# A change to a kernel

A Trainium2 kernel in raw Bass. Each change is traced through the code before it is run; then its result is given, and at the end why.

## The inputs

From the reference program:

~~~python
D_MODEL = 2048
BATCH = 1
SEQ = 512
DEPTH = 1
DEC_BATCH = 8
DEC_SEQ = 1
PAST_LEN = 4096
PAGE_SIZE = 128
GROUP_WIDTH = D_MODEL // 4
SSD_WIDTH = GROUP_WIDTH
SSD_HEAD_DIM = 64
SSD_HEADS = SSD_WIDTH // SSD_HEAD_DIM
SSD_GROUPS = 2
SSD_STATE = 64
SSD_CONV = 4
SSD_CHUNK = 128
XBC_WIDTH = SSD_WIDTH + 2 * SSD_GROUPS * SSD_STATE
S5_WIDTH = GROUP_WIDTH
S5_CH = 16
S5_GROUPS = S5_WIDTH // S5_CH
S5_STATE = 64
SC_WIDTH = GROUP_WIDTH
SC_CONV = 3
POOL_WIDTH = GROUP_WIDTH
POOL_WINDOWS = (2, 4, 8, 16)
POOL_GROUP = POOL_WIDTH // len(POOL_WINDOWS)
POOL_HIST = max(POOL_WINDOWS) - 1
N_MEM = 256
XA_HEADS = 4
XA_HEAD_DIM = D_MODEL // XA_HEADS
D_FF = 4 * D_MODEL
EPS = 1e-6
IN_SPLIT_SIZES = (SSD_WIDTH, XBC_WIDTH, SSD_HEADS, S5_WIDTH, SC_WIDTH, SC_WIDTH, SC_WIDTH, POOL_WIDTH)
IN_WIDTH = sum(IN_SPLIT_SIZES)
kernel_name = 'hymba_ssd_s5_conv_pool_step'
~~~

The reference program's inputs, by name, type and shape:

~~~text
x_prompt: float32 [1, 512, 2048]
x_sample: float32 [8, 1, 2048]
mem_prompt: float32 [1, 256, 2048]
state_ssd_conv: float32 [1, 8, 3, 768]
state_ssd: float32 [1, 8, 8, 64, 64]
state_s5_re: float32 [1, 8, 32, 64]
state_s5_im: float32 [1, 8, 32, 64]
state_sconv: float32 [1, 8, 2, 512]
state_pool: float32 [1, 8, 15, 512]
cache_mem_k: float32 [1, 8, 256, 4, 512]
cache_mem_v: float32 [1, 8, 256, 4, 512]
norm_mix_g: float32 [1, 2048]
w_in: float32 [1, 2048, 3848]
ssd_conv_w: float32 [1, 4, 768]
ssd_conv_b: float32 [1, 768]
ssd_dt_bias: float32 [1, 8]
ssd_a_log: float32 [1, 8]
ssd_d: float32 [1, 8]
s5_lam_re: float32 [1, 32, 64]
s5_lam_im: float32 [1, 32, 64]
s5_log_dt: float32 [1, 32]
s5_b_re: float32 [1, 32, 64, 16]
s5_b_im: float32 [1, 32, 64, 16]
s5_c_re: float32 [1, 32, 16, 64]
s5_c_im: float32 [1, 32, 16, 64]
s5_d: float32 [1, 512]
s5_w_glu: float32 [1, 512, 512]
s5_b_glu: float32 [1, 512]
sc_conv_w: float32 [1, 3, 512]
pool_w: float32 [1, 4, 128, 128]
pool_scale: float32 [1, 512]
mix_out_g: float32 [1, 2048]
w_out: float32 [1, 2048, 2048]
norm_xa_g: float32 [1, 2048]
norm_mem_g: float32 [1, 2048]
w_q: float32 [1, 2048, 2048]
w_k: float32 [1, 2048, 2048]
w_v: float32 [1, 2048, 2048]
w_o: float32 [1, 2048, 2048]
norm_mlp_g: float32 [1, 2048]
w_up: float32 [1, 2048, 8192]
w_down: float32 [1, 8192, 2048]
final_norm_g: float32 [2048]
~~~

## The kernel

This version passes the check below. Parts that the changes do not touch are left out, as marked.

~~~python
from contextlib import ExitStack
import numpy as np
import concourse.bass as bass
from concourse import mybir
from concourse.alu_op_type import AluOpType as ALU
F32 = mybir.dt.float32
F32R = mybir.dt.float32r
ACT = mybir.ActivationFunctionType
AX = mybir.AxisListType
P = 128
D = 2048
KT = D // P
SEQ = 512
NS = 8
TOK = SEQ + NS
HALF = TOK // 2
# ... lines 17 to 19 left out
DFF = 4 * D
# ... lines 21 to 24 left out
NC = SEQ // CH
NST = 16
XAH = 4
# ... lines 28 to 30 left out
PH = 15
# ... lines 32 to 39 stand in the diff
PI2_C = float(2 * np.pi - PI2_A - PI2_B)
# ... lines 41 to 43 left out
FIRST = (0, 2, 1, 3)
# ... lines 45 to 63 left out
    return c
class Steps:
    def __init__(self, eng, own):
        self.eng, self.own, self.n, self.loop_i, self.per = eng, own, {}, [], {}
    def __call__(self, ins, sem=None):
        sem = sem or self.own
# ... lines 70 to 82 stand in the diff
    pass
def build(nc, io, consts_ap, outs):
    xscr = nc.dram_tensor("xscr", [P, KT, TOK], F32, kind="Internal").ap()
    uscr = nc.dram_tensor("uscr", [IN_W, TOK], F32, kind="Internal").ap()
# ... lines 87 to 91 left out
    R_H = base
    R_A = R_H + KT * TOK * 4
    R_B = R_A + 2 * KT * TOK * 4
    R_W = R_B + 2 * KT * TOK * 4
    R_S = R_W + 10 * 4096
    here = {"at": R_S}
    def at(name, shape, off, dt=F32):
        return nc.alloc_sbuf_tensor_at(name, shape, dt, offset=off)
# ... lines 100 to 108 left out
    with ctx:
        def sem(name):
            return ctx.enter_context(nc.semaphore(name))
# ... lines 112 to 114 left out
        LO = KT * TOK * 4
# ... lines 116 to 121 left out
        q = at("q", [P, KT, TOK], R_A)
        oh = at("oh", [P, KT, TOK], R_B, F32R)
# ... lines 124 to 131 stand in the diff
        xnat = at("xnat", [P, 5, D], R_B)
        mnat = at("mnat", [P, 2, D], R_B + 40960)
# ... lines 134 to 144 left out
        sm = at("sm", [P, 24, NST], R_B + 12288)
# ... lines 146 to 152 left out
        BU = R_B + 32768
# ... lines 154 to 162 left out
        tb = at("tb", [P, NC, P], R_A + 33152)
# ... lines 164 to 178 left out
        pu = at("pu", [P, 2, PH + TOK + 1], BU + 8320)
# ... lines 180 to 188 left out
        zt = at("zt", [P, 2, TOK], BU + 21440)
# ... lines 190 to 200 left out
        ones = small("ones", [P, P])
        causal = small("causal", [P, P])
        mks = small("mks", [P, 112])
# ... lines 204 to 206 left out
        scw = small("scw", [P, 4, 3])
# ... lines 208 to 216 stand in the diff
        dwl = small("dwl", [P, KT, NH], F32R)
# ... lines 218 to 229 left out
        hsq = at("hsq", [P, TOK], here["at"])
# ... lines 231 to 234 left out
        lin = ctx.enter_context(nc.psum_tensor("lin", [P, 4, 512], F32))
        aux = ctx.enter_context(nc.psum_tensor("aux", [P, 4, 512], F32))
        s = Signals()
        s.cst_in = sem("cst_in")
        s.gain_in = sem("gain_in")
        s.gmix_in = sem("gmix_in")
        s.par_in = sem("par_in")
        s.x_in0 = sem("x_in0")
# ... lines 243 to 249 stand in the diff
        s.xs_st = sem("xs_st")
        s.raw0 = sem("raw0")
        s.raw1 = sem("raw1")
        s.w_hi = sem("w_hi")
        s.w_lo = sem("w_lo")
        s.pe_unit = sem("pe_unit")
        s.tile_free = sem("tile_free")
# ... lines 257 to 260 left out
        s.sq_done = sem("sq_done")
        s.ss_done = sem("ss_done")
        s.stat_mm = sem("stat_mm")
        s.inv_done = sem("inv_done")
# ... lines 265 to 300 left out
        s.pl_ev = sem("pl_ev")
# ... lines 302 to 313 stand in the diff
        s.dt_ask = sem("dt_ask")
        s.dt_act = sem("dt_act")
# ... lines 316 to 323 stand in the diff
        s.sm_ev = sem("sm_ev")
# ... lines 325 to 378 left out
        s.spv = sem("spv")
# ... lines 380 to 388 stand in the diff
        s.pe_own = sem("pe_own")
        s.act_own = sem("act_own")
# ... lines 391 to 403 stand in the diff
        def flat(t):
            return t[:].rearrange("p k n -> p (k n)")
        def lin_tile(b):
            return lin[:, 2 * b:2 * b + 2, 0:HALF]
        def kp(w):
# ... lines 409 to 414 stand in the diff
        block = ctx.enter_context(nc.Block())
        @block.sync
        def _(sp):
            def load_tokens(c):
# ... lines 419 to 425 stand in the diff
                    sp.wait_ge(s.w_lo, pos - 1)
                slot = FIRST[pos]
                sp.dma_start(raw[:, pos % 2, :].rearrange("p (k n) -> p k n", n=P),
                             kp(io["w_in"])[:, 8 * (slot % 2):8 * (slot % 2) + 8,
                                            C_U5 + P * (slot // 2):C_U5 + P * (slot // 2) + P]).then_inc(raw_rdy[pos % 2], 16)
            def load(T, slot, src, shape):
                sp.wait_ge(s.w_hi, 4 * T + (slot - 1))
                sp.wait_ge(s.w_lo, 4 * T + (slot - 1))
                dst = raw[:, slot % 2, :].rearrange("p (k n) -> p k n", n=shape)
                sp.dma_start(dst, src).then_inc(raw_rdy[slot % 2], 16)
            def load_pair(T, w, col, k0=0, turned=0):
                load_slots(T, w, col, range(4), k0, turned)
            def load_slots(T, w, col, slots, k0=0, turned=0):
                for slot in slots:
                    load(T, slot, kp(w)[:, bass.ds(k0 + 8 * ((slot + turned) % 2), 8), bass.ds(col + P * (slot // 2), P)], P)
            def dma(out, in_, sm):
                sp.dma_start(out, in_).then_inc(sm, 16)
# ... lines 443 to 481 left out
            def load_piece(hd, i):
# ... lines 483 to 492 left out
                src = io["cache_k" if kv == 0 else "cache_v"][b].rearrange("(m p) n -> p m n", p=P)
# ... lines 494 to 497 left out
            for hd in range(XAH):
# ... lines 499 to 516 left out
                elif hd == XAH - 2:
                    load_pair(T_O, io["w_o"], 0)
                for i in range(12, 16):
# ... lines 520 to 530 stand in the diff
                dma(outs["y_prompt"].rearrange("(t p) n -> p t n", p=P)[:, :, w], ynat[:, 0:4, w], s.out_st)
                dma(outs["y_sample"][:, w], ynat[0:NS, 4, w], s.out_st)
            sp.wait_ge(s.out_st, 16 * N_OUT)
        @block.gpsimd
        def _(pool):
            step = Steps(pool, s.pool_own)
            def lo_unit(T, slot):
                pool.wait_ge(s.w_hi, 4 * T + slot + 1)
# ... lines 539 to 566 left out
            for k in range(KT):
                pool.wait_ge(s.sq_done, k + 1)
# ... lines 569 to 575 left out
            for n in range(8, 52):
# ... lines 577 to 584 stand in the diff
            def hi_units(first, last, T0=T_KV):
                for g in range(first, last):
                    slot, n = g % 4, 4 * T0 + g
                    act.wait_ge(raw_rdy[slot % 2], 16 * (n // 2 + 1))
                    act.wait_ge(s.pe_unit, n - 3)
                    act.activation(whi[:, slot, :], raw[:, slot % 2, :], ACT.Copy).then_inc(s.w_hi, 1)
            def hi_first(pos):
                act.wait_ge(raw_rdy[pos % 2], 16 * (pos // 2 + 1))
                act.activation(whi[:, FIRST[pos], :], raw[:, pos % 2, :], ACT.Copy).then_inc(s.w_hi, 1)
            def hi_turn(T):
                hi_slots(T, range(4))
            def hi_slots(T, slots):
                for slot in slots:
                    act.wait_ge(raw_rdy[slot % 2], 32 * T + 16 * (slot // 2 + 1))
                    act.wait_ge(s.pe_unit, 4 * T + (slot - 3))
                    act.activation(whi[:, slot, :], raw[:, slot % 2, :], ACT.Copy).then_inc(s.w_hi, 1)
            def dma(out, in_, sm):
                act.dma_start(out, in_).then_inc(sm, 16)
# ... lines 603 to 611 stand in the diff
                    act.wait_ge(s.ss_done, n)
                act.activation(sqt[:], src, ACT.Square).then_inc(s.sq_done, 1)
            mov = {0: xh}
            act.wait_ge(s.gmix_in, 16)
            for k in range(KT):
                for pos in ((0, 1), (2,), (3,))[k] if k < 3 else ():
                    hi_first(pos)
                if k == 12:
                    act.wait_ge(s.par_in, 16 * N_PAR)
                    act.activation(dwh[:], dwt[:], ACT.Copy).then_inc(s.dt_hi, 1)
# ... lines 622 to 624 left out
            dma(xscr, xT[:], s.xs_st)
# ... lines 626 to 632 stand in the diff
            act.wait_ge(s.x_tr, KT)
            for i, g in enumerate(("s5_b_re", "s5_b_im")):
# ... lines 635 to 638 left out
            act.wait_ge(s.ss_done, KT)
# ... lines 640 to 666 left out
            def store_u(T):
                for t in (2 * T, 2 * T + 1):
                    act.wait_ge(s.tile_free, t + 1)
                    src = stg[:, t % 2, :] if t >= 6 else (sqt[:], ssq[:])[t % 2]
# ... lines 671 to 687 left out
            def load_short(i):
                for j, c0 in enumerate((C_C, C_HV, C_B)):
# ... lines 690 to 698 stand in the diff
            load_short(1)
# ... lines 700 to 821 left out
            for hd in range(NH):
                act.wait_ge(s.g_pre, hd + 1)
                act.activation(gm[:, hd % 2, :], gm[:, hd % 2, :], ACT.Exp).then_inc(s.g_exp, 1)
                if hd % 2 == 0:
                    i = hd // 2
# ... lines 827 to 833 stand in the diff
# ... lines 834 to 838 left out
            def mix_hi(k):
                act.activation(mixh[:, k, :], y[:, k, :], ACT.Copy).then_inc(s.split_hi, 1)
# ... lines 841 to 876 left out
            def residual_pair(m, n, t, mo, g):
                for i in range(2):
                    act.wait_ge(s.tile_free, t + (i + 1))
                    act.wait_ge(s.ss_done, n + i)
                    src = flat(h)[:, bass.ds(TOK * (m + i), TOK)]
                    act.activation(flat(mo)[:, bass.ds(TOK * (m + i), TOK)], src, ACT.Copy,
                                   scale=gains[:, g, bass.ds(m + i, 1)]).then_inc(s.split_hi, 1)
                    act.activation(sqt[:], src, ACT.Square).then_inc(s.sq_done, 1)
# ... lines 885 to 899 left out
            for hd in range(XAH):
                last = hd == XAH - 1
# ... lines 902 to 927 left out
            with act.Fori(0, 8) as p:
# ... lines 929 to 963 stand in the diff
                step(act.activation(ynat[:, 0:4, P * k:P * k + P],
                                    aux[:, 2 * (k % 2), :].rearrange("p (t n) -> p t n", t=4), ACT.Copy), s.f_nat)
# ... lines 966 to 969 left out
        def _(pe):
            step = Steps(pe, s.pe_own)
            def out_unit(T, i, half, t, hi, lo, ready, order):
                if half == 0 and not (isinstance(t, int) and t < 2):
                    pe.wait_ge(s.tile_free, t - 1)
                slot = 2 * i + half
                pe.wait_ge(s.w_lo, 4 * T + slot + 1)
                for n in range(8 * half, 8 * half + 8):
# ... lines 978 to 980 left out
                    wh = whi[:, slot, P * (k % 8):P * (k % 8) + P]
                    wl = wlo[:, slot, P * (k % 8):P * (k % 8) + P]
# ... lines 983 to 986 left out
                mm.then_inc(s.pe_unit, 1)
# ... lines 988 to 990 left out
            def pair(T, t, hi, lo, ready=None, order=range(KT)):
                out_tile(T, 0, t, hi, lo, ready, order)
                out_tile(T, 1, t + 1, hi, lo, ready, order)
# ... lines 994 to 1008 stand in the diff
                    for i in range(4):
                        pe.transpose(aux[:, b, P * i:P * i + P], xnat[:, i, P * k:P * k + P], idn[:])
                    pe.transpose(aux[:, b + 1, 0:NS], xnat[0:NS, 4, P * k:P * k + P], idn[0:NS, 0:NS]).then_inc(s.x_tr, 1)
                kk = k - 2
                if kk == 0:
                    pe.wait_ge(s.w_lo, 2)
                if kk == 8:
                    pe.wait_ge(s.w_lo, 4)
                if kk >= 0:
                    pe.wait_ge(s.split_lo, kk + 1)
                    for i in range(2):
                        slot = 2 * i + kk // 8
                        wh = whi[:, slot, P * (kk % 8):P * (kk % 8) + P]
                        wl = wlo[:, slot, P * (kk % 8):P * (kk % 8) + P]
                        for part, (w, m) in enumerate(((wh, xh), (wh, xl), (wl, xh))):
                            for f in range(2):
                                mm = pe.matmul(lin[:, 2 * i + f, 0:HALF], w, m[:, kk, HALF * f:HALF * f + HALF],
                                               start=(kk == 0 and part == 0), stop=(kk == KT - 1 and part == 2))
                        if kk == 7 and i == 0:
# ... lines 1028 to 1034 stand in the diff
                for n, (w, m) in enumerate(((dwh, xh), (dwh, xl), (dwl, xh))):
# ... lines 1036 to 1228 left out
            mm.then_inc(s.tm_tr, 1)
# ... lines 1230 to 1236 stand in the diff
                    mm = pe.matmul(aux[:, 2 + g, P * c:P * c + P], xc[r:r + 64, 4, CH * c:CH * c + CH],
# ... lines 1238 to 1241 left out
            for j in range(4):
# ... lines 1243 to 1246 left out
                else:
# ... lines 1248 to 1255 stand in the diff
                if i >= 1:
# ... lines 1257 to 1339 left out
            with pe.Fori(1, 8) as p:
                pair(p + T_O, 2 * p + O_O, oh, ol)
# ... lines 1342 to 1356 stand in the diff
                if k >= 2:
# ... lines 1358 to 1364 left out
        def _(v):
            step = Steps(v, s.dve_own)
            def tt(out, a, b, op, sm=None):
                step(v.tensor_tensor(out, a, b, op), sm)
# ... lines 1369 to 1373 left out
            def stt(out, a, sc, b, op0, op1, sm=None):
                step(v.scalar_tensor_tensor(out=out, in0=a, scalar=sc, in1=b, op0=op0, op1=op1), sm)
            def cp(out, a, sm=None):
                step(v.tensor_copy(out, a), sm)
# ... lines 1378 to 1398 left out
            def evict_u(t):
# ... lines 1400 to 1407 left out
                    out = stg[:, t % 2, :]
# ... lines 1409 to 1416 stand in the diff
# ... lines 1417 to 1618 left out
            v.wait_ge(s.tm_tr, 1)
# ... lines 1620 to 1627 stand in the diff
                   causal[:].unsqueeze(1).to_broadcast([P, NC, CH]), ALU.mult, s.sm_ev)
            short_conv(2)
            short_conv(3)
            for j in range(4):
                v.wait_ge(s.ea_act, j + 1)
                cp(decs[:, j, :], gm[:, j % 2, CH - 1:SEQ:CH])
# ... lines 1634 to 1640 stand in the diff
                n = PH + SEQ
                src, dst = u, a
                for d in range(i + 1):
                    sh, lo = 1 << d, PH - (w - (2 << d))
                    tt(dst[:, lo:n], src[:, lo:n], src[:, lo - sh:n - sh], ALU.add)
                    src, dst = dst, (b if dst is a else a)
# ... lines 1647 to 1772 left out
            def residual_pair(T, m, n, lo, g):
                for i in range(2):
                    v.wait_ge(s.pe_unit, 4 * T + (2 * i + 2))
                    w = bass.ds(TOK * (m + i), TOK)
                    ht = flat(h)[:, w]
                    tt(halves(ht), lin_tile(i), halves(ht), ALU.add, s.tile_free)
                    if lo is not None:
                        v.wait_ge(s.split_hi, n + (i + 1))
                        stt(flat(lo[0])[:, w], ht, gains[:, g, bass.ds(m + i, 1)], flat(lo[1])[:, w].bitcast(F32),
                            ALU.mult, ALU.subtract, s.split_lo)
                    if n is not None:
                        v.wait_ge(s.sq_done, (4 * KT if lo is None else 0) + n + (i + 1))
                        tt(ssq[:], ssq[:], sqt[:], ALU.add, s.ss_done)
# ... lines 1786 to 1863 left out
# ... lines 1864 to 1899 stand in the diff
                stt(h[:, k, :], h[:, k, :], gains[:, 5, k:k + 1], rB[:], ALU.mult, ALU.mult, s.f_ev)
# ... lines 1901 to 1914 left out
_SHORT = {"mem_prompt": "mem", "cache_mem_k": "cache_k", "cache_mem_v": "cache_v"}
# ... lines 1916 to 1925 left out
def kernel(**inputs):
# ... lines 1927 to 1929 left out
    arrays, io = {}, {}
    for name, shape in _IN.items():
        a = np.ascontiguousarray(inputs[name]).reshape(shape)
        arrays["in_" + name] = a
        io[_SHORT.get(name, name)] = nc.dram_tensor("in_" + name, shape, mybir.dt.from_np(a.dtype), kind="ExternalInput").ap()
# ... lines 1935 to 1940 left out
~~~

## The check

Each version is built for the chip and then run in the instruction-level simulator with its race detector on. The run must end, and the outputs must be finite and agree with the reference within bounds. A version can fail by a data race, a semaphore race, a deadlock, NaN or inf, wrong values, a read of memory that it has not written, or a refusal by the build. The simulator fills memory that was never written with NaN and refuses most reads of bytes that still belong to an earlier tile.

## Change 1, to the kernel above

~~~diff
--- before.py
+++ after.py
@@ -32,8 +32,13 @@
 C_Z, C_XBC, C_DT, C_U5, C_B, C_C, C_HV, C_POOL = 0, 512, 1280, 1288, 1800, 2312, 2824, 3336
 IN_W = 3848
 T_KV, T_OUT, T_Q, T_O, T_MLP = 15, 31, 39, 47, 55
-N_CHUNK = DFF // D
-T_END = T_MLP + 16 * N_CHUNK
+C_FF = 1024
+N_CHUNK = DFF // C_FF
+N_UP, N_DN = 4, 8
+U_MLP, U_C = 4 * T_MLP, 4 * N_UP + 7 * N_DN
+L_C = 4 * N_UP + 5 * N_DN
+F_C = 2 * N_UP + 3 * N_DN
+R_C = 32 * N_UP + 16 * (N_DN // 2)
 O_KV, O_OUT, O_Q, O_O, O_MLP = 30, 38, 54, 70, 86
 PI2_A = 6.28125
 PI2_B = float((np.float32(2 * np.pi - PI2_A).view(np.uint32) & np.uint32(0xFFFFE000)).view(np.float32))
@@ -70,13 +75,15 @@
         ins.then_inc(sem, 1)
         self.n[sem] = self.n.get(sem, 0) + 1
         at = self.n[sem]
-        for i, per in self.loop_i:
+        for i, per, _ in self.loop_i:
             at = i * per.get(sem, 0) + at
         self.eng.wait_ge(sem, at)
     def enter(self, i, per):
-        self.loop_i.append((i, {s: c for s, c in per}))
+        self.loop_i.append((i, {s: c for s, c in per}, dict(self.n)))
     def leave(self, turns):
-        _, per = self.loop_i.pop()
+        _, per, before = self.loop_i.pop()
+        for k, v in self.n.items():
+            assert v - before.get(k, 0) == per.get(k, 0), (k, v, before.get(k, 0), per.get(k, 0))
         for k, c in per.items():
             self.n[k] = self.n.get(k, 0) + c * (turns - 1)
 class Signals:
@@ -124,8 +131,11 @@
         ol = at("ol", [P, KT, TOK], R_B + LO, F32R)
         mh = at("mh", [P, KT, TOK], R_A, F32R)
         ml = at("ml", [P, KT, TOK], R_A + LO, F32R)
-        fh = at("fh", [P, KT, TOK], R_B, F32R)
-        fl = at("fl", [P, KT, TOK], R_B + LO, F32R)
+        fh = at("fh", [P, 7, 4, HALF], R_B, F32R)
+        fl = at("fl", [P, 7, 4, HALF], R_B + 7 * 4 * HALF * 4, F32R)
+        uu = at("uu", [P, 8, HALF], R_B + 2 * 7 * 4 * HALF * 4)
+        sqf = at("sqf", [P, 2, TOK], R_A)
+        ssf = at("ssf", [P, TOK], R_A + 2 * TOK * 4)
         raw = at("raw", [P, 2, 1024], R_W)
         whi = at("whi", [P, 4, 1024], R_W + 8192, F32R)
         wlo = at("wlo", [P, 4, 1024], R_W + 8192 + 16384, F32R)
@@ -208,9 +218,15 @@
         c4 = small("c4", [P, 4, 4])
         dtb = small("dtb", [NH, 4])
         rB = small("rB", [P, TOK])
+        W2 = here["at"]
+        rawb = at("rawb", [P, 2, 1024], W2)
+        s1 = at("s1", [P, 4, P], W2 + 8192)
+        s2 = at("s2", [P, 4, P], W2 + 10240)
+        ck = at("ck", [P, 3, HALF], W2 + 12288)
+        c_p1, c_p5, c_u2, c_u3 = ck[:, 0, :], ck[:, 1, :], ck[:, 2, :], uu[:, 7, :]
+        assert W2 + 12288 + 3 * HALF * 4 <= 229344
         ssq = small("ssq", [P, TOK])
         sqt = small("sqt", [P, TOK])
-        upr = at("upr", [P, TOK], here["at"])
         dtr = small("dtr", [NH, TOK])
         dwt = small("dwt", [P, KT, NH])
         dwh = small("dwh", [P, KT, NH], F32R)
@@ -243,7 +259,6 @@
         s.x_in1 = sem("x_in1")
         s.x_in2 = sem("x_in2")
         s.x_in3 = sem("x_in3")
-        s.x_in4 = sem("x_in4")
         s.mem_in = sem("mem_in")
         s.st_in = sem("st_in")
         s.s5_in = sem("s5_in")
@@ -302,12 +317,9 @@
         s.cv_in0 = sem("cv_in0")
         s.sc_in0 = sem("sc_in0")
         s.sc_in1 = sem("sc_in1")
-        s.pu0 = sem("pu0")
-        s.pu1 = sem("pu1")
-        s.z_in0 = sem("z_in0")
-        s.z_in1 = sem("z_in1")
+        s.pz_in0 = sem("pz_in0")
+        s.pz_in1 = sem("pz_in1")
         s.sel_in = sem("sel_in")
-        s.cst2_in = sem("cst2_in")
         s.cv_in1 = sem("cv_in1")
         s.cv_acc = sem("cv_acc")
         s.cv_act = sem("cv_act")
@@ -316,8 +328,6 @@
         s.dt_done = sem("dt_done")
         s.tm_tr = sem("tm_tr")
         s.tm_ev = sem("tm_ev")
-        s.tb_tr = sem("tb_tr")
-        s.tb_ev = sem("tb_ev")
         s.xt_tr = sem("xt_tr")
         s.xt_ev = sem("xt_ev")
         s.sc_mm = sem("sc_mm")
@@ -380,9 +390,14 @@
         s.po_ev = sem("po_ev")
         s.so_tr = sem("so_tr")
         s.so_ev = sem("so_ev")
-        s.up_sq = sem("up_sq")
         s.hid_hi = sem("hid_hi")
         s.hid_lo = sem("hid_lo")
+        s.rawb0 = sem("rawb0")
+        s.rawb1 = sem("rawb1")
+        s.w_sum = sem("w_sum")
+        s.w_lod = sem("w_lod")
+        s.c_cp = sem("c_cp")
+        s.up_u = sem("up_u")
         s.f_ev = sem("f_ev")
         s.f_tr = sem("f_tr")
         s.f_nat = sem("f_nat")
@@ -391,13 +406,13 @@
         s.dve_own = sem("dve_own")
         s.pool_own = sem("pool_own")
         raw_rdy = (s.raw0, s.raw1)
-        x_in = (s.x_in0, s.x_in1, s.x_in2, s.x_in3, s.x_in4)
+        rawb_rdy = (s.rawb0, s.rawb1)
+        x_in = (s.x_in0, s.x_in1, s.x_in2, s.x_in3)
         pj = (s.pj0, s.pj1)
         kv_out = (s.kv0, s.kv1)
         cv_in = (s.cv_in0, s.cv_in1)
         sc_in = (s.sc_in0, s.sc_in1)
-        pu_in = (s.pu0, s.pu1)
-        z_in = (s.z_in0, s.z_in1)
+        pz_in = (s.pz_in0, s.pz_in1)
         pc_in = (s.pc0, s.pc1, s.pc2, s.pc3)
         def halves(t):
             return t.rearrange("p (a b) -> p a b", a=2)
@@ -409,6 +424,26 @@
             return w.rearrange("(k p) n -> p k n", p=P)
         def copied(k):
             return k + 1 + (k + 1) // 4
+        def blocks(buf):
+            k1, k2 = (buf[:, k, :].rearrange("p (k n) -> p k n", k=4) for k in range(2))
+            return k1[:, :, 0:P], k2[:, :, 0:P], k1[:, :, P:2 * P], k2[:, :, P:2 * P]
+        def sources(buf):
+            a11, a12, a21, a22 = blocks(buf)
+            return a11, s1[:], s2[:], a11, a21, a12, a22
+        def slot7(t, i):
+            return t[:, i // 2, 512 * (i % 2):512 * (i % 2) + 512]
+        def quad(t):
+            return t.rearrange("p (k n) -> p k n", k=4)
+        raws = (raw, rawb)
+        def banks(par):
+            return ((lin[:, 0, 0:HALF], lin[:, 1, 0:HALF], lin[:, 2, 0:HALF]) if par == 0 else
+                    (lin[:, 3, 0:HALF], aux[:, 0, 0:HALF], aux[:, 1, 0:HALF]))
+        def hcol(m, f):
+            return flat(h)[:, bass.ds(TOK * m + HALF * f, HALF)]
+        def up_n(c, p, slot):
+            return U_C * c + 4 * p + (U_MLP + slot + 1)
+        def dn_n(c, q, i):
+            return U_C * c + 7 * q + (U_MLP + 4 * N_UP + i + 1)
         def in_row(t):
             return C_U5 + P * t if t < 20 else P * (t - 20)
         ctx.enter_context(nc.allow_non_contiguous_dma(reason="small parameters and states"))
@@ -419,7 +454,7 @@
                 sp.dma_start(xnat[:, 0:4, 512 * c:512 * c + 512],
                              io["x_prompt"].rearrange("(t p) n -> p t n", p=P)[:, :, 512 * c:512 * c + 512]).then_inc(x_in[c], 16)
             load_tokens(0)
-            sp.dma_start(xnat[0:NS, 4, :], io["x_sample"]).then_inc(x_in[4], 16)
+            sp.dma_start(xnat[0:NS, 4, :], io["x_sample"]).then_inc(x_in[0], 16)
             def load_first(pos):
                 if pos >= 2:
                     sp.wait_ge(s.w_hi, pos - 1)
@@ -520,11 +555,51 @@
                     load_piece(hd, i)
             with sp.Fori(1, 8) as p:
                 load_pair(p + T_O, io["w_o"], 256 * p)
-            with sp.Fori(0, N_CHUNK) as c:
-                with sp.Fori(0, 8) as p:
-                    load_pair(16 * c + p + T_MLP, io["w_up"], 2048 * c + 256 * p)
-                with sp.Fori(0, 8) as p:
-                    load_pair(16 * c + p + (T_MLP + 8), io["w_down"], 256 * p, 16 * c)
+            def load_up(c, p):
+                for slot in range(4):
+                    if isinstance(p, int) and slot < 2:
+                        if slot == 0:
+                            sp.wait_ge(s.w_lo, L_C * c + U_MLP - 5 * 1)
+                        else:
+                            sp.wait_ge(s.w_lod, 16 * c - 2)
+                    else:
+                        sp.wait_ge(s.w_lo, L_C * c + 4 * p + (U_MLP + slot - 1))
+                    sp.dma_start(raw[:, slot % 2, :].rearrange("p (k n) -> p k n", n=P),
+                                 kp(io["w_up"])[:, 8 * (slot % 2):8 * (slot % 2) + 8,
+                                                bass.ds(C_FF * c + P * p + 512 * (slot // 2), P)]
+                                 ).then_inc(raw_rdy[slot % 2], 16)
+            def load_down(c, q, par):
+                for k in range(2):
+                    if isinstance(q, int) and q == 0:
+                        sp.wait_ge(s.w_lo, L_C * c + (U_MLP + 4 * N_UP - 1 + k))
+                    elif k == 0:
+                        sp.wait_ge(s.w_lo, L_C * c + 5 * q + (U_MLP + 4 * N_UP - 5))
+                    else:
+                        sp.wait_ge(s.w_lod, 16 * c + 2 * q - 2)
+                    src = kp(io["w_down"])[:, bass.ds(8 * c + 4 * k, 4), bass.ds(256 * q, 256)]
+                    sp.dma_start(raws[par][:, k, :].rearrange("p (k n) -> p k n", n=256),
+                                 src).then_inc((raw_rdy, rawb_rdy)[par][k], 16)
+            def load_chunk(c, first):
+                for p in range(1):
+                    if first:
+                        load_slots(T_MLP, io["w_up"], 0, (0, 1))
+                        for slot in (2, 3):
+                            sp.wait_ge(s.w_lo, U_MLP + slot - 1)
+                            sp.dma_start(raw[:, slot % 2, :].rearrange("p (k n) -> p k n", n=P),
+                                         kp(io["w_up"])[:, 8 * (slot % 2):8 * (slot % 2) + 8, 512:512 + P]
+                                         ).then_inc(raw_rdy[slot % 2], 16)
+                    else:
+                        load_up(c, 0)
+                with sp.Fori(1, N_UP) as p:
+                    load_up(c, p)
+                load_down(c, 0, 0)
+                load_down(c, 1, 1)
+                with sp.Fori(1, N_DN // 2) as r:
+                    load_down(c, 2 * r, 0)
+                    load_down(c, 2 * r + 1, 1)
+            load_chunk(0, True)
+            with sp.Fori(1, N_CHUNK) as c:
+                load_chunk(c, False)
             for c in range(4):
                 sp.wait_ge(s.f_nat, copied(4 * c + 3))
                 w = slice(512 * c, 512 * c + 512)
@@ -577,8 +652,24 @@
                 lo_unit(2 + n // 4, n % 4)
                 if n - 4 in S5_AT and S5_AT.index(n - 4) + 2 < NST:
                     table(S5_AT.index(n - 4) + 2)
-            with pool.Fori(T_KV, T_END) as T:
+            with pool.Fori(T_KV, T_MLP) as T:
                 lo_turn(T)
+            def lo_up(c, p):
+                for slot in range(4):
+                    pool.wait_ge(s.w_hi, up_n(c, p, slot))
+                    pool.tensor_tensor(wlo[:, slot, :], raw[:, slot % 2, :], whi[:, slot, :].bitcast(F32),
+                                       ALU.subtract).then_inc(s.w_lo, 1)
+            def lo_down(c, q, par):
+                for i, src in enumerate(sources(raws[par])[0:5]):
+                    pool.wait_ge(s.w_hi, dn_n(c, q, i))
+                    pool.tensor_tensor(quad(slot7(wlo, i)), src, quad(slot7(whi, i)).bitcast(F32),
+                                       ALU.subtract).then_inc(s.w_lo, 1)
+            with pool.Fori(0, N_CHUNK) as c:
+                with pool.Fori(0, N_UP) as p:
+                    lo_up(c, p)
+                with pool.Fori(0, N_DN // 2) as r:
+                    lo_down(c, 2 * r, 0)
+                    lo_down(c, 2 * r + 1, 1)
         @block.scalar
         def _(act):
             step = Steps(act, s.act_own)
@@ -603,9 +694,9 @@
             dma(idn[:], consts_ap[:, 0:128], s.cst_in)
             for i, g in enumerate(("norm_mix_g", "mix_out_g", "norm_xa_g", "norm_mem_g", "norm_mlp_g", "final_norm_g")):
                 dma(gains[:, i, :], io[g].rearrange("(k p) -> p k", p=P), s.gain_in if i else s.gmix_in)
-            dma(ones[:], consts_ap[:, 128:256], s.cst2_in)
-            dma(causal[:], consts_ap[:, 256:384], s.cst2_in)
-            dma(mks[:], consts_ap[:, 384:496], s.cst2_in)
+            dma(ones[:], consts_ap[:, 128:256], s.gain_in)
+            dma(causal[:], consts_ap[:, 256:384], s.gain_in)
+            dma(mks[:], consts_ap[:, 384:496], s.gain_in)
             def split_tile(n, k, src, g):
                 act.activation(mov[n // KT][:, k, :], src, ACT.Copy, scale=gains[:, g, k:k + 1]).then_inc(s.split_hi, 1)
                 if n >= 1:
@@ -626,7 +717,7 @@
             def root(n):
                 act.wait_ge(s.inv_done, n + 1)
                 act.activation(rB[:], rB[:], ACT.Sqrt).then_inc(s.r_ready, 1)
-            act.wait_ge(s.gain_in, 16 * 5)
+            act.wait_ge(s.gain_in, 16 * 8)
             hi_slots(1, (0,))
             root(0)
             hi_slots(1, (1, 2, 3))
@@ -690,9 +781,9 @@
                     o = 2 if j == 0 else 0
                     dma(scb[:, i % 2, j, o:o + TOK], uscr[c0 + P * i:c0 + P * i + P, :], sc_in[i % 2])
             def load_pool(i):
-                dma(pu[:, i % 2, PH:PH + TOK], uscr[C_POOL + P * i:C_POOL + P * i + P, :], pu_in[i % 2])
+                dma(pu[:, i % 2, PH:PH + TOK], uscr[C_POOL + P * i:C_POOL + P * i + P, :], pz_in[i % 2])
             def load_z(i):
-                dma(zt[:, i % 2, :], uscr[C_Z + P * i:C_Z + P * i + P, :], z_in[i % 2])
+                dma(zt[:, i % 2, :], uscr[C_Z + P * i:C_Z + P * i + P, :], pz_in[i % 2])
             for i in range(6):
                 load_conv(i)
             load_short(0)
@@ -827,7 +918,7 @@
                     if i >= 2:
                         act.wait_ge(s.z_use, i - 1)
                         load_z(i)
-                    act.wait_ge(z_in[i % 2], 16 * (i // 2 + 1))
+                    act.wait_ge(pz_in[i % 2], 16 * (i // 2 + 3))
                     act.activation(zt[:, i % 2, :], zt[:, i % 2, :], ACT.Silu).then_inc(s.z_act, 1)
                 hi_units(49 + 2 * hd, 51 + 2 * hd - (hd == 7))
                 if 1 <= hd <= 4:
@@ -929,35 +1020,78 @@
                 hi_turn(p + (T_O + 1))
                 residual_pair(2 * p, 2 * p + 3 * KT, 2 * p + O_O, mh, 4)
             root(6)
-            def up_pair(c, p):
-                hi_turn(16 * c + p + (T_MLP + 1))
+            def hi_up(c, p, slot):
+                act.wait_ge(raw_rdy[slot % 2], R_C * c + 32 * p + (32 * T_MLP + 16 * (slot // 2 + 1)))
+                if isinstance(p, int):
+                    act.wait_ge(s.pe_unit, U_C * c + (U_MLP - 7 + min(2 * slot + 1, 6) + 1))
+                else:
+                    act.wait_ge(s.pe_unit, up_n(c, p - 1, slot))
+                act.activation(whi[:, slot, :], raw[:, slot % 2, :], ACT.Copy).then_inc(s.w_hi, 1)
+            def hi_down(c, q, r, par, i):
+                if i in (0, 5, 6):
+                    k = 0 if i == 0 else 1
+                    if par == 0:
+                        act.wait_ge(raw_rdy[k], R_C * c + 16 * r + (32 * T_MLP + 32 * N_UP + 16))
+                    else:
+                        act.wait_ge(rawb_rdy[k], 64 * c + 16 * r + 16)
+                else:
+                    act.wait_ge(s.w_sum, 32 * c + 4 * q + (0, 1, 3, 4, 2)[i])
+                if isinstance(q, int) and q == 0:
+                    act.wait_ge(s.pe_unit, up_n(c, N_UP - 1, i // 2))
+                else:
+                    act.wait_ge(s.pe_unit, dn_n(c, q - 1, i))
+                act.activation(quad(slot7(whi, i)), sources(raws[par])[i], ACT.Copy).then_inc(s.w_hi, 1)
+            def hidden_hi(c, p):
+                for g, (a, b) in enumerate(((0, 2), (2, 3), (3, 5), (5, 7))):
+                    act.wait_ge(s.up_u, 16 * c + 4 * p + (g + 1))
+                    act.activation(fh[:, a:b, bass.ds(p, 1), :].rearrange("p a b n -> p a (b n)"), uu[:, a:b, :],
+                                   ACT.Copy).then_inc(s.hid_hi, 1)
+            def keep(c, q, i, out, par, bank):
+                act.wait_ge(s.pe_unit, dn_n(c, q, i))
+                act.activation(out, banks(par)[bank], ACT.Copy).then_inc(s.c_cp, 1)
+            def down_period(c, q, par, after):
+                act.wait_ge(s.tile_free, F_C * c + 3 * q + (O_MLP + 2 * N_UP))
+                keep(c, q, 0, c_p1, par, 0)
+                after(0)
+                keep(c, q, 1, c_p5, par, 1)
+                after(1)
+                keep(c, q, 2, c_u2, par, 0)
+                after(2)
+                after(3)
+                keep(c, q, 4, c_u3, par, 0)
+                for i in (4, 5, 6):
+                    after(i)
+            def then_down(c, q, r, par):
+                return lambda i: hi_down(c, q, r, par, i)
+            def squares(m0):
                 for i in range(2):
-                    act.wait_ge(s.tile_free, 32 * c + 2 * p + (O_MLP + i + 1))
-                    step(act.activation(hsq[:], upr[:], ACT.Square), s.up_sq)
-                    act.activation(fh[:, bass.ds(2 * p + i, 1), :], hsq[:], ACT.Copy).then_inc(s.hid_hi, 1)
+                    act.wait_ge(s.tile_free, F_C * (N_CHUNK - 1) + 3 * (m0 // 2) + (O_MLP + 2 * N_UP + 3))
+                    act.wait_ge(s.ss_done, 4 * KT + max(m0 + i - 1, 0))
+                    act.activation(sqf[:, i, :], h[:, m0 + i, :], ACT.Square).then_inc(s.sq_done, 1)
+            def chunk(c, last):
+                with act.Fori(0, N_UP - 1) as p:
+                    for slot in range(4):
+                        hi_up(c, p + 1, slot)
+                    hidden_hi(c, p)
+                for i in range(7):
+                    hi_down(c, 0, 0, 0, i)
+                hidden_hi(c, N_UP - 1)
+                if not last:
+                    with act.Fori(0, N_DN // 2 - 1) as r:
+                        down_period(c, 2 * r, 0, then_down(c, 2 * r + 1, r, 1))
+                        down_period(c, 2 * r + 1, 1, then_down(c, 2 * r + 2, r + 1, 0))
+                    down_period(c, N_DN - 2, 0, then_down(c, N_DN - 1, N_DN // 2 - 1, 1))
+                    down_period(c, N_DN - 1, 1, lambda i: hi_up(c + 1, 0, {1: 0, 3: 1, 5: 2, 6: 3}[i]) if i in (1, 3, 5, 6) else None)
+                else:
+                    for q in range(N_DN):
+                        if q:
+                            squares(2 * q - 2)
+                        down_period(c, q, q % 2, then_down(c, q + 1, (q + 1) // 2, (q + 1) % 2) if q < N_DN - 1 else
+                                    lambda i: None)
+                    squares(2 * N_DN - 2)
             with act.Fori(0, N_CHUNK - 1) as c:
-                step.enter(c, [(s.up_sq, 16)])
-                with act.Fori(0, 8) as p:
-                    step.enter(p, [(s.up_sq, 2)])
-                    up_pair(c, p)
-                step.leave(8)
-                with act.Fori(0, 8) as p:
-                    hi_turn(16 * c + p + (T_MLP + 9))
-            step.leave(N_CHUNK - 1)
-            with act.Fori(0, 8) as p:
-                step.enter(p, [(s.up_sq, 2)])
-                up_pair(N_CHUNK - 1, p)
-            step.leave(8)
-            L = 16 * (N_CHUNK - 1)
-            def last_pair(p):
-                for i in range(2):
-                    act.wait_ge(s.tile_free, 2 * p + (O_MLP + 32 * (N_CHUNK - 1) + 16 + i + 1))
-                    act.wait_ge(s.ss_done, 2 * p + (4 * KT + i))
-                    act.activation(sqt[:], flat(h)[:, bass.ds(TOK * (2 * p + i), TOK)], ACT.Square).then_inc(s.sq_done, 1)
-            with act.Fori(0, 7) as p:
-                hi_turn(p + (T_MLP + L + 9))
-                last_pair(p)
-            last_pair(7)
+                chunk(c, False)
+            chunk(N_CHUNK - 1, True)
             root(7)
             for k in range(KT):
                 act.wait_ge(s.f_tr, k + 1)
@@ -994,15 +1128,14 @@
             def statistics(n, count, bank):
                 pe.wait_ge(s.ss_done, count)
                 for f in range(2):
-                    mm = pe.matmul(aux[:, bank + f, 0:HALF], ones[:], ssq[:, HALF * f:HALF * f + HALF],
+                    mm = pe.matmul(aux[:, bank + f, 0:HALF], ones[:], (ssf if n == 7 else ssq)[:, HALF * f:HALF * f + HALF],
                                    start=True, stop=True)
                 mm.then_inc(s.stat_mm, 1)
             pe.wait_ge(s.cst_in, 16)
-            pe.wait_ge(x_in[4], 16)
             for k in range(KT + 2):
                 if k < KT:
                     if k % 4 == 0:
-                        pe.wait_ge(x_in[k // 4], 16)
+                        pe.wait_ge(x_in[k // 4], 16 if k else 32)
                     if k >= 2:
                         pe.wait_ge(s.x_ev, k - 1)
                     b = 2 * (k % 2)
@@ -1028,7 +1161,7 @@
                             mm.then_inc(s.pe_unit, 1)
                         if kk == 15:
                             mm.then_inc(s.pe_unit, i + 1)
-            pe.wait_ge(s.cst2_in, 48)
+            pe.wait_ge(s.gain_in, 16 * 8)
             statistics(0, KT, 2)
             pe.wait_ge(s.dt_lo, 1)
             for kk in range(KT):
@@ -1230,7 +1363,7 @@
             pe.wait_ge(s.cv_act, 6)
             for c in range(NC):
                 mm = pe.transpose(aux[:, 1, P * c:P * c + P], xc[:, 4, CH * c:CH * c + CH], idn[:])
-            mm.then_inc(s.tb_tr, 1)
+            mm.then_inc(s.tm_tr, 1)
             for g in range(2):
                 r = 64 * g
                 for c in range(NC):
@@ -1248,8 +1381,7 @@
                     pe.wait_ge(s.ea_act, j - 1)
                 pe.matmul(aux[:, 2 + j % 2, :], selG[:, j, :], dtw[:, 3, 0:SEQ], start=True, stop=True).then_inc(s.ea_mm, 1)
             kv_units(17, 20)
-            pe.wait_ge(s.tm_ev, 1)
-            pe.wait_ge(s.tb_ev, 1)
+            pe.wait_ge(s.tm_ev, 2)
             pe.wait_ge(s.pl_in, 16)
             for i in range(4):
                 pe.wait_ge(s.mx_pool, i + 1)
@@ -1342,15 +1474,54 @@
             out_tile(T_MLP, 0, O_MLP, mh, ml, (s.split_lo, 3 * KT))
             statistics(6, 4 * KT, 2)
             out_tile(T_MLP, 1, O_MLP + 1, mh, ml, None)
-            with pe.Fori(1, 8) as p:
-                pair(p + T_MLP, 2 * p + O_MLP, mh, ml)
-            with pe.Fori(0, 8) as p:
-                pair(p + (T_MLP + 8), 2 * p + (O_MLP + 16), fh, fl, (s.hid_lo, 0))
+            def up_pair(c, p):
+                for i in range(2):
+                    for half in range(2):
+                        slot = 2 * i + half
+                        if half == 0:
+                            pe.wait_ge(s.tile_free, F_C * c + 2 * p + (O_MLP + i - 1))
+                        pe.wait_ge(s.w_lo, L_C * c + 4 * p + (U_MLP + slot + 1))
+                        for n in range(8 * half, 8 * half + 8):
+                            wh = whi[:, slot, P * (n % 8):P * (n % 8) + P]
+                            wl = wlo[:, slot, P * (n % 8):P * (n % 8) + P]
+                            for part, (w, m) in enumerate(((wh, mh), (wh, ml), (wl, mh))):
+                                for f in range(2):
+                                    mm = pe.matmul(lin[:, 2 * i + f, 0:HALF], w, m[:, n, HALF * f:HALF * f + HALF],
+                                                   start=(n == 0 and part == 0), stop=(n == KT - 1 and part == 2))
+                        mm.then_inc(s.pe_unit, 1)
+            def down_pair(c, q, par):
+                x, y_, z = banks(par)
+                pe.wait_ge(s.tile_free, F_C * c + 3 * q + (O_MLP + 2 * N_UP - 1))
+                for i, (bank, opens, copied_) in enumerate(((x, True, 0), (y_, True, 0), (x, False, 1), (y_, False, 2),
+                                                            (x, False, 3), (z, True, 0), (x, False, 4))):
+                    if i < 5:
+                        pe.wait_ge(s.w_lo, L_C * c + 5 * q + (U_MLP + 4 * N_UP + i + 1))
+                    else:
+                        pe.wait_ge(s.w_lod, 16 * c + 2 * q + (i - 4))
+                    if copied_:
+                        pe.wait_ge(s.c_cp, 32 * c + 4 * q + copied_)
+                    if i == 5:
+                        pe.wait_ge(s.tile_free, F_C * c + 3 * q + (O_MLP + 2 * N_UP))
+                    for k in range(4):
+                        if par == 0 and k == 3:
+                            pe.wait_ge(s.hid_lo, 16 * c + (12 + (1, 1, 2, 3, 3, 4, 4)[i]))
+                        wh = slot7(whi, i)[:, P * k:P * k + P]
+                        wl = slot7(wlo, i)[:, P * k:P * k + P]
+                        for part, (w, m) in enumerate(((wh, fh), (wh, fl), (wl, fh))):
+                            mm = pe.matmul(bank, w, m[:, i, k, :], start=(opens and k == 0 and part == 0),
+                                           stop=(k == 3 and part == 2), skip_group_check=True)
+                    mm.then_inc(s.pe_unit, 1)
+            def down(c):
+                with pe.Fori(0, N_DN // 2) as r:
+                    down_pair(c, 2 * r, 0)
+                    down_pair(c, 2 * r + 1, 1)
+            with pe.Fori(1, N_UP) as p:
+                up_pair(0, p)
+            down(0)
             with pe.Fori(1, N_CHUNK) as c:
-                with pe.Fori(0, 8) as p:
-                    pair(16 * c + p + T_MLP, 32 * c + 2 * p + O_MLP, mh, ml)
-                with pe.Fori(0, 8) as p:
-                    pair(16 * c + p + (T_MLP + 8), 32 * c + 2 * p + (O_MLP + 16), fh, fl, (s.hid_lo, 16 * c))
+                with pe.Fori(0, N_UP) as p:
+                    up_pair(c, p)
+                down(c)
             statistics(7, 5 * KT, 2)
             for k in range(KT):
                 pe.wait_ge(s.f_ev, k + 1)
@@ -1409,8 +1580,7 @@
                 tt(halves(out), lin_tile(t % 2), halves(rB[:]), ALU.mult, s.tile_free)
             evict_u(0)
             evict_u(1)
-            v.wait_ge(s.cst2_in, 48)
-            v.wait_ge(s.gain_in, 16 * 5)
+            v.wait_ge(s.gain_in, 16 * 8)
             v.wait_ge(s.xs_st, 16)
             step(v.tensor_copy(sm[:, 23, :], s5p[:, 5, :]), s.s5_ask)
             v.wait_ge(s.s5_act, 1)
@@ -1620,8 +1790,8 @@
             src = aux[:, 0, 0:128].rearrange("p (c j h) -> p c j h", c=NC, j=4)
             for j in range(3):
                 ts(tm[:, j, :, :], src[:, :, j, :], -1.0 if j == 2 else 1.0, sm=s.tm_ev if j == 2 else None)
-            v.wait_ge(s.tb_tr, 1)
-            cp(tb[:].rearrange("p a b -> p (a b)"), aux[:, 1, :], s.tb_ev)
+            v.wait_ge(s.tm_tr, 2)
+            cp(tb[:].rearrange("p a b -> p (a b)"), aux[:, 1, :], s.tm_ev)
             for g in range(2):
                 v.wait_ge(s.sc_mm, g + 1)
                 tt(smk[:, g, :, :], aux[:, 2 + g, :].rearrange("p (a b) -> p a b", a=NC),
@@ -1634,7 +1804,7 @@
                 tt(cj[:, j, :], xc[:, 5, 0:SEQ], gm[:, j % 2, :], ALU.mult, s.cj_ev)
             evict_kv(1)
             def pool_rows(i, w):
-                v.wait_ge(pu_in[i % 2], 16 * (i // 2 + 1))
+                v.wait_ge(pz_in[i % 2], 16 * (i // 2 + 1))
                 u = pu[:, i % 2, :]
                 step(v.memset(u[:, 0:PH], 0.0))
                 a, b = pt2[:, 0, :], pt2[:, 1, :]
@@ -1864,36 +2034,109 @@
             residual(T_O, 3 * KT, (ml, mh), 4)
             inverse(6, D, 2)
             v.wait_ge(s.r_ready, 7)
-            def up_pair(T, c, p):
+            def up_pair(c, p):
+                def take(i, b, bank, sm=None):
+                    stt(uu[:, b, :], lin[:, bank, 0:HALF], 0.0, rB[:, HALF * i:HALF * i + HALF], ALU.max, ALU.mult, sm)
+                def square(b):
+                    tt(uu[:, b, :], uu[:, b, :], uu[:, b, :], ALU.mult)
+                def hidden_lo(g, a, b):
+                    v.wait_ge(s.hid_hi, 16 * c + 4 * p + (g + 1))
+                    w = (slice(None), slice(a, b), bass.ds(p, 1), slice(None))
+                    tt(fl[w].rearrange("p a b n -> p a (b n)"), uu[:, a:b, :],
+                       fh[w].bitcast(F32).rearrange("p a b n -> p a (b n)"), ALU.subtract, s.hid_lo)
+                v.wait_ge(s.pe_unit, up_n(c, p, 1))
+                take(0, 0, 0)
+                take(1, 6, 1, s.tile_free)
+                square(0)
+                square(6)
+                tt(uu[:, 1, :], uu[:, 6, :], uu[:, 0, :], ALU.subtract, s.up_u)
+                hidden_lo(0, 0, 2)
+                v.wait_ge(s.pe_unit, up_n(c, p, 3))
+                take(1, 3, 3)
+                square(3)
+                tt(uu[:, 2, :], uu[:, 3, :], uu[:, 1, :], ALU.subtract, s.up_u)
+                take(0, 5, 2, s.tile_free)
+                hidden_lo(1, 2, 3)
+                tt(uu[:, 4, :], uu[:, 3, :], uu[:, 6, :], ALU.subtract, s.up_u)
+                square(5)
+                tt(uu[:, 6, :], uu[:, 5, :], uu[:, 2, :], ALU.subtract, s.up_u)
+                hidden_lo(2, 3, 5)
+                hidden_lo(3, 5, 7)
+            def sums(c, q, r, par, part):
+                a11, a12, a21, a22 = blocks(raws[par])
+                if part == 0:
+                    for k in range(2):
+                        if par == 0:
+                            v.wait_ge(raw_rdy[k], R_C * c + 16 * r + (32 * T_MLP + 32 * N_UP + 16))
+                        else:
+                            v.wait_ge(rawb_rdy[k], 64 * c + 16 * r + 16)
+                    tt(s1[:], a21, a22, ALU.add, s.w_sum)
+                    tt(a21, a11, a21, ALU.subtract, s.w_sum)
+                elif part == 1:
+                    tt(s2[:], s1[:], a11, ALU.subtract, s.w_sum)
+                else:
+                    v.wait_ge(s.w_lo, L_C * c + 5 * q + (U_MLP + 4 * N_UP + 1))
+                    tt(a11, a12, s2[:], ALU.subtract, s.w_sum)
+            def lo_down(c, q, par):
+                for i in (5, 6):
+                    v.wait_ge(s.w_hi, dn_n(c, q, i))
+                    tt(quad(slot7(wlo, i)), sources(raws[par])[i], quad(slot7(whi, i)).bitcast(F32), ALU.subtract, s.w_lod)
+            def kept(c, q, n, buf, m, f):
+                v.wait_ge(s.c_cp, 32 * c + 4 * q + n)
+                tt(hcol(m, f), hcol(m, f), buf, ALU.add)
+            def product(c, q, i, bank, m, f):
+                v.wait_ge(s.pe_unit, dn_n(c, q, i))
+                tt(hcol(m, f), bank, hcol(m, f), ALU.add, s.tile_free)
+            def down_pair(c, q, par, nxt):
+                x, y_, z = banks(par)
+                m0, m1 = 2 * q, 2 * q + 1
+                lo_down(c, q, par)
+                kept(c, q, 1, c_p1, m0, 0)
+                if nxt:
+                    sums(*nxt, 0)
+                kept(c, q, 2, c_p5, m1, 1)
+                if nxt:
+                    sums(*nxt, 1)
+                kept(c, q, 3, c_u2, m0, 1)
+                product(c, q, 3, y_, m0, 1)
+                if nxt:
+                    sums(*nxt, 2)
+                kept(c, q, 4, c_u3, m1, 1)
+                product(c, q, 5, z, m0, 0)
+                product(c, q, 6, x, m1, 0)
+            def norm_add(m0):
                 for i in range(2):
-                    v.wait_ge(s.pe_unit, 4 * T + (2 * i + 2))
-                    n = 16 * c + 2 * p
-                    stt(halves(upr[:]), lin_tile(i), 0.0, halves(rB[:]), ALU.max, ALU.mult, s.tile_free)
-                    v.wait_ge(s.hid_hi, n + (i + 1))
-                    w = bass.ds(TOK * (2 * p + i), TOK)
-                    tt(flat(fl)[:, w], hsq[:], flat(fh)[:, w].bitcast(F32), ALU.subtract, s.hid_lo)
-            per_up = [(s.tile_free, 2), (s.hid_lo, 2)]
+                    v.wait_ge(s.sq_done, 4 * KT + m0 + i + 1)
+                    if m0 + i == 0:
+                        cp(ssf[:], sqf[:, 0, :], s.ss_done)
+                    else:
+                        tt(ssf[:], ssf[:], sqf[:, i, :], ALU.add, s.ss_done)
+            def chunk(c, last):
+                n_up = [(s.tile_free, 2), (s.up_u, 4), (s.hid_lo, 4), (s.dve_own, 6)]
+                with v.Fori(0, N_UP - 1) as p:
+                    step.enter(p, n_up)
+                    up_pair(c, p)
+                    step.leave(N_UP - 1)
+                for part in range(3):
+                    sums(c, 0, 0, 0, part)
+                up_pair(c, N_UP - 1)
+                if not last:
+                    with v.Fori(0, N_DN // 2 - 1) as r:
+                        step.enter(r, [(s.tile_free, 6), (s.w_sum, 8), (s.w_lod, 4), (s.dve_own, 8)])
+                        down_pair(c, 2 * r, 0, (c, 2 * r + 1, r, 1))
+                        down_pair(c, 2 * r + 1, 1, (c, 2 * r + 2, r + 1, 0))
+                        step.leave(N_DN // 2 - 1)
+                    down_pair(c, N_DN - 2, 0, (c, N_DN - 1, N_DN // 2 - 1, 1))
+                    down_pair(c, N_DN - 1, 1, None)
+                else:
+                    for q in range(N_DN):
+                        down_pair(c, q, q % 2, (c, q + 1, (q + 1) // 2, (q + 1) % 2) if q < N_DN - 1 else None)
+                        norm_add(2 * q)
             with v.Fori(0, N_CHUNK - 1) as c:
-                step.enter(c, [(s.hid_lo, 16), (s.tile_free, 32)])
-                with v.Fori(0, 8) as p:
-                    step.enter(p, per_up)
-                    up_pair(16 * c + p + T_MLP, c, p)
-                    step.leave(8)
-                with v.Fori(0, 8) as p:
-                    step.enter(p, [(s.tile_free, 2)])
-                    residual_pair(16 * c + p + (T_MLP + 8), 2 * p, None, None, None)
-                    step.leave(8)
+                step.enter(c, [(s.tile_free, F_C), (s.up_u, 16), (s.hid_lo, 16), (s.w_sum, 32), (s.w_lod, 16), (s.dve_own, 56)])
+                chunk(c, False)
                 step.leave(N_CHUNK - 1)
-            L = N_CHUNK - 1
-            with v.Fori(0, 8) as p:
-                step.enter(p, per_up)
-                up_pair(p + (T_MLP + 16 * L), L, p)
-                step.leave(8)
-            step(v.memset(ssq[:], 0.0))
-            with v.Fori(0, 8) as p:
-                step.enter(p, [(s.tile_free, 2), (s.ss_done, 2)])
-                residual_pair(p + (T_MLP + 16 * L + 8), 2 * p, 2 * p, None, None)
-                step.leave(8)
+            chunk(N_CHUNK - 1, True)
             inverse(7, D, 2)
             v.wait_ge(s.r_ready, 8)
             for k in range(KT):
~~~

### Trace

1. Hunks, in order.
   - Constants: `C_FF` 1024, so `N_CHUNK` = 8. `U_C` = 16+56 = 72, `L_C` = 56, `F_C` = 32, `R_C` = 192.
   - `Steps.leave` gains an assert.
   - SBUF: `fh`/`fl` become [P,7,4,260]; `uu`, `sqf`, `ssf`, `rawb`, `s1`, `s2` and `ck` are new.
   - Semaphores: `x_in4`, `cst2_in`, `pu`/`z`, `tb_tr`/`tb_ev` are merged; `rawb0/1`, `w_sum`, `w_lod`, `c_cp`, `up_u` are new.
   - SP: `load_up`, `load_down`. Pool: `lo_up`, `lo_down`. ACT: `hi_up`, `hi_down`, `hidden_hi`, `keep`, `squares`.
   - PE: `up_pair`, and `down_pair` with seven products on banks lin0-2 or lin3, aux0, aux1. DVE: `sums`, `kept`, `product`, `norm_add`.

2. Merged semaphores. `x_in0` gets 16+16 and PE waits for 32. `gain_in` gets five gains and three constants, and the printed waits ask for 128. `tm_tr` is raised to 1 and 2 by PE in order, with DVE waiting 1, then 2. All are full counts. `pz_in` carries two pool loads, then z at 48 and 64. Whether `load_z(0)` is issued only after `pool_rows(2)` has met its 32 stands in omitted lines.

3. Assert in `leave`. Per `up_pair`, tile_free is 2, `up_u` 4, `hid_lo` 4, and `dve_own` 6 (takes 0 and 3, four squares). Per `down_pair`, tile_free is 3, `w_lod` 2, `dve_own` 4, `w_sum` 4. A chunk gives 8+24 = 32, 16, 16, 32, 16 and 24+32 = 56, as entered. The two-q loop gives 6, 8, 4, 8. No printed assert fires.

4. Space. `fh` is 29120 B, `fl` ends at 58240, and `uu` adds 8320, ending at 66560 = 2·33280, exactly the R_B region. `rawb` overlays `ssq`/`sqt`. Its first load waits for w_lo 236, after every up product of chunk 0, hence after `statistics(6)`. Other names placed behind W2 are partly omitted.

5. Raw buffers. `load_down(c,0,0)` waits for U+15 and U+16, the last lows of up slots 2 and 3. For q=2, k=0 waits for U+16+5, all of q=0's Pool lows, and k=1 waits for w_lod 2. `load_up(c,0)` waits for L_C·c+U−5, which is q=6 fully low, and 16c−2. `sums` overwrites a11 only after `w_lo` U+16+5q+1, the low of product 0. These hold.

6. Weight slots. `hi_up(c+1,0,slot)` waits for product min(2·slot+1,6): slot 0 needs 0 and 1, slot 3 needs 6. `hi_down` at q=0 waits for up slot i//2, and later for product i of q−1. Pool's and DVE's lows wait on `w_hi`, so they inherit it.

7. PSUM. PE q=0 waits for tile_free 93 for lin0/lin1, and 94 before z = lin2. Up p=0 of the next chunk waits for F_C·c+85 on lin0/1 (last used by q=6), then 86 for lin2/3. Products 2, 3, 4 and 6 wait for `c_cp` 1, 2, 3 and 4 before adding to a copied bank. The additions use no start flag after a start in that bank, so, as the Trainium skill's PSUM page says, set bits make them accumulate.

8. Arithmetic. The sources are A11, S1, S2, S4, S3, A12, A22. The moving terms are B11, B12−B11, B22−T1, B22, B22−B12, B21, B21−T2. Tile (m0,0) gets P1+P2. Tile (m0,1) gets U2 plus P5+P3. Tile (m1,1) gets P5 plus U3, and (m1,0) gets U3+A22·(B21−T2). This is Winograd's form, signs right. Is `fh` for k<3 ready without a `hid_lo` wait? tile_free 93 follows DVE's waited `hid_lo` steps of p=2, so yes. For k=3 the values 13,13,14,15,15,16,16 match the groups.

9. Progress. ACT runs seven `hi_down` before `hidden_hi(3)`. These need up units of p=3, and `sums(c,0)`, which DVE runs before `up_pair(3)`; its last part needs Pool's product-0 low, which needs only ACT's product-0 high. No cycle. The end-of-chunk `hi_up` follows keeps 1, 2 and 4 where PE needs them.

10. `ck` and `uu[7]`. ACT's keep for q waits for tile_free 94+3q, so DVE has finished q−1's reads. `uu[0:7]` is rewritten only after all four `hid_hi` waits.

11. `s1` and `s2` have one copy each. Who reads them? ACT (`hi_down` i=1, 2), DVE itself in `sums`, and Pool in `lo_down`: `for i, src in enumerate(sources(raws[par])[0:5])`, reading `s1` at i=1 and `s2` at i=2. Who rewrites them? DVE inside `down_pair(q)`: `kept(c, q, 1, ...)`, then `sums(*nxt, 0)` with `tt(s1[:], a21, a22, ...)` for q+1.
    Take c=0, q=0, U=220. Pool's read of `s1` ends with w_lo 238.
    - DVE's `lo_down` waits w_hi for i=5, 6: ACT only.
    - `kept` waits c_cp 1, set after PE unit 237, which waited w_lo 237, product 0 only.
    - The raw wait for q=1 rests on w_lo 236 and w_lod 0.
    - DVE's own earlier wait was w_lo 237.

    None reaches 238. PE waits for 238 only before product 1, after the increment that released ACT.

12. Does ACT carry the missing edge? `hi_down` waits on raw, `w_sum` and PE units of q−1, or of the up stage at q=0. `w_sum` 4 rests on w_lo 237. Pool's i=1 subtraction has no edge to ACT. Middle trip q=4: the needed count is 220+16+20+2 = 258, and the chain gives 257. Also `s2`: `sums` part 1 follows `kept(...,2,...)`, which proves product 1's low, while Pool's `s2` read is product 2's. Both are one short, at every q that has a next pair. Engines run independently, so only a semaphore orders these.

13. Tail. `squares` waits for tile_free of its pair and for ss_done 64+m0+i−1, protecting `sqf`. `ssf` and `sqf` lie over `mh`, whose last PE read precedes the down stage. Closed.

14. Weighing. Counts, banks, arithmetic and progress close. What stays open is DVE's write of `s1`/`s2` for q+1 against Pool's read for q, met first in chunk 0, q=0. Pool normally runs well ahead, so values would probably be right, but nothing orders the pair, and a detector following semaphore order should report a data race. The doubt is whether it judges by order or by actual overlap.

Verdict before the run: it fails with a data race (chance of passing: 38 in 100).

### Result

The version failed with a data race.

~~~text
RaceCondition: Single-core race (core 0)
WRITE(s1_149) without proper synchronization with prior op READ(s1_149) which is Pool instruction #356, but this WRITE is only synchronized with Pool instructions through #355.
Prior Instruction I-1617 :  PL TensorTensor wait:S[w_hi]>=R[Pool_tmp_1614] out=[dt.float32r@wlo_70_set+512:[[4096, 128], [1, 512]]] in=[dt.float32@s1_149_set:[[512, 128], [1, 512]], dt.float32@whi_69_set+512:[[4096, 128], [1, 512]]] op=AluOpType.subtract  update:S[w_lo]++1
Current Instruction I-15907 : DVE TensorTensor wait:S[rawb1]>=R[DVE_tmp_15903] out=[dt.float32@s1_149_set:[[512, 128], [1, 512]]] in=[dt.float32@rawb_148_set+128:[[2048, 128], [256, 4], [1, 128]], dt.float32@rawb_148_set+1152:[[2048, 128], [256, 4], [1, 128]]] op=AluOpType.add  update:S[w_sum]++1
  Fil
~~~

## Trying a fix

Step 11 already found this fault. The message names its pair: DVE's WRITE of s1_149 in `sums` for q=1, against Pool instruction #356, the product 1 low reading `s1`. Synchronization reaches only #355, product 0's low. The single `s2` has the same gap, against product 2's low.

~~~diff
--- before.py
+++ after.py
@@ -2066,4 +2066,5 @@
                 a11, a12, a21, a22 = blocks(raws[par])
                 if part == 0:
+                    v.wait_ge(s.w_lo, L_C * c + 5 * q + (U_MLP + 4 * N_UP - 2))
                     for k in range(2):
                         if par == 0:
~~~

For q=1 of chunk 0 the wait is 220+5+14 = 239, product 2's low of q=0, so Pool's reads of `s1` and `s2` both precede their rewriting. At q=0 it asks for up slot 1 of p=3, which the raw load already needed. No cycle arises: DVE's `lo_down` has already waited for all of that pair's highs. The remaining risk is a later race in the tail or at the chunk boundary. Chance of passing: 83 in 100.

The patched version passed the check.

The run confirms that the reported race is gone and that no other fault shows. The version was not run on a chip. The patch cures the fault: the wait orders real reads before real writes. It asks slightly more than `s1` needs, 239 where 238 would do, so the `s1` write gives up its overlap with Pool's product 2 low. No run tested the `s2` part alone. No further place to mend is shown.

## Why change 1 failed

The rule comes from the Trainium skill's architecture page: engines run in parallel, are ordered only by semaphores, and unsynced access to the same memory is a real hazard. Before the change the streamed weights whose high and low parts are taken stood in `raw`, which SP refilled after `sp.wait_ge(s.w_lo, ...)` in `load`; the body of Pool's old low step is left out. The new scratch is refilled by DVE, whose waits reached only product 0's low before the `s1` write and product 1's before the `s2` write. A chip could therefore subtract from overwritten weights; how often it would was not measured.

The trace in hindsight. Steps 11 and 12 decided it, and both hold, for `s1` and for `s2`.

Step 4 is false in "after every up product of chunk 0". `w_lo` 236 rests on `w_hi` 236, whose `hi_up` waited for `pe_unit` 232, so only products through p=2 are proved. Its conclusion about `statistics(6)` still holds, since PE issues it before the products of up slots 2 and 3 of p=0, which are among those proved.

The patched version orders `s2` by the same wait as `s1`. Step 14's doubt is settled: the checker judges by order. Steps 2 and 4 leaned partly on left-out lines (`load_z(0)`, names behind W2).

To carry over. When a single-copy scratch buffer is refilled for the next pair while several engines read it, list every reader and check by count that the writer's waits, directly or through another engine, reach at least each reader's last read, since a wait met through product i need not prove every engine's read i+1.
